# A change to a kernel

A Trainium2 kernel in raw Bass for eight cores. Each change is traced through the code before it is run; then its result is given, and at the end why.

## The inputs

From the reference program:

~~~python
D_MODEL = 1024
BATCH = 8
SEQ = 2048
DEPTH = 2
DEC_BATCH = 128
DEC_SEQ = 1
PAST_LEN = 16384
PAGE_SIZE = 128
N_MIXERS = 2
N_LAYERS_A = (DEPTH + 1) // 2
N_LAYERS_B = DEPTH // 2
D_FF = 2816
CONV_A_WIDTH = 31
CONV_B_WIDTH = 3
RMS_EPS = 1e-6
LN_EPS = 1e-5
FFN_RES_WEIGHT = 0.5
kernel_name = "hybrid_conformer_shortconv_decoder_step"
def setup_inputs(seed: int = 0) -> dict:
    key = jax.random.key(seed)
    ks = iter(jax.random.split(key, 32))
    f32 = jnp.float32
    D = D_MODEL
    def nrm(shape, scale):
        return jax.random.normal(next(ks), shape, f32) * scale
    def gain(shape):
        return 1.0 + 0.02 * jax.random.normal(next(ks), shape, f32)
    return {
        "x_prompt": nrm((BATCH, SEQ, D), 1.0),
        "x_sample": nrm((DEC_BATCH, DEC_SEQ, D), 1.0),
        "state_conv_a": nrm((N_LAYERS_A, DEC_BATCH, CONV_A_WIDTH - 1, D), 1.0),
        "state_conv_b": nrm((N_LAYERS_B, DEC_BATCH, CONV_B_WIDTH - 1, D), 1.0),
        "ffn1_norm": gain((DEPTH, D)),
        "ffn1_w_gate": nrm((DEPTH, D, D_FF), D ** -0.5),
        "ffn1_w_up": nrm((DEPTH, D, D_FF), D ** -0.5),
        "ffn1_w_down": nrm((DEPTH, D_FF, D), D_FF ** -0.5),
        "mix_norm": gain((DEPTH, D)),
        "ffn2_norm": gain((DEPTH, D)),
        "ffn2_w_gate": nrm((DEPTH, D, D_FF), D ** -0.5),
        "ffn2_w_up": nrm((DEPTH, D, D_FF), D ** -0.5),
        "ffn2_w_down": nrm((DEPTH, D_FF, D), D_FF ** -0.5),
        "final_norm": gain((D,)),
        "a_w_pw1": nrm((N_LAYERS_A, D, 2 * D), D ** -0.5),
        "a_b_pw1": nrm((N_LAYERS_A, 2 * D), 0.02),
        "a_w_dw": nrm((N_LAYERS_A, CONV_A_WIDTH, D), CONV_A_WIDTH ** -0.5),
        "a_b_dw": nrm((N_LAYERS_A, D), 0.02),
        "a_ln_g": gain((N_LAYERS_A, D)),
        "a_ln_b": nrm((N_LAYERS_A, D), 0.02),
        "a_w_pw2": nrm((N_LAYERS_A, D, D), D ** -0.5),
        "a_b_pw2": nrm((N_LAYERS_A, D), 0.02),
        "b_w_in": nrm((N_LAYERS_B, D, 3 * D), D ** -0.5),
        "b_w_conv": nrm((N_LAYERS_B, CONV_B_WIDTH, D), CONV_B_WIDTH ** -0.5),
        "b_w_out": nrm((N_LAYERS_B, D, D), D ** -0.5),
    }
~~~

## The kernel

This version passes the check below. Parts that the changes do not touch are left out, as marked.

~~~python
import collections
import contextlib
import numpy as np
import concourse.bass as bass
import concourse.mybir as mybir
from concourse.bass_utils import run_bass_kernel_spmd
F32 = mybir.dt.float32
BF16 = mybir.dt.bfloat16
U8 = mybir.dt.uint8
I16 = mybir.dt.int16
U32 = mybir.dt.uint32
AF = mybir.ActivationFunctionType
# ... lines 13 to 19 left out
TT = SEQ + NSAMP
KC = 8
CA_W = 31
CB_W = 3
TILES = [(0, 412), (412, 412), (824, 412), (1236, 412), (1648, 416)]
NT = len(TILES)
# ... lines 26 to 32 left out
C_MIXN = (16, 24)
# ... lines 34 to 57 left out
HB_W = 2080
O_X = 0
O_XN = O_X + KC * TT * 4
O_HB = O_XN + KC * TT * 2
# ... lines 62 to 65 left out
O_ONES = O_MASK + 64
O_ST = O_ONES + 256
O_RS = O_ST + 4096
O_SQ = O_RS + 4096
O_S = O_SQ + 8192
O_CB = O_S
# ... lines 72 to 83 left out
O_ACCB = max(O_SB + 4096, O_QS + 512)
ARENA = O_ACCB + 1024
class Prog:
# ... lines 87 to 91 left out
    def tick(self, sem, amount):
        self.cnt[sem] = self.cnt.get(sem, 0) + amount
        return (sem, self.cnt[sem])
    def wait(self, eng, tk):
        if tk is None:
            return
        sem, val = tk
        if self.waited[eng].get(sem, 0) >= val:
            return
        self.waited[eng][sem] = val
        self.ops[eng].append(("wait", sem, val))
    def emit(self, eng, fn, waits=(), sem="auto", amount=1):
        for w in waits:
            self.wait(eng, w)
        if sem == "auto":
            sem = "p_" + eng
        tk = None
        if sem is not None:
            tk = self.tick(sem, amount)
        self.ops[eng].append(("op", fn, (sem, amount) if sem is not None else None))
        return tk
def build_program(stop_after=6):
    nc = bass.Bass("TRN2", target_bir_lowering=False)
    P = Prog()
# ... lines 116 to 141 left out
    arena = es.enter_context(nc.sbuf_tensor("arena", [128, ARENA], U8))
    psum = es.enter_context(nc.psum_tensor("ps", [128, 8, 512], F32))
    def view(off, shape, dt):
        isz = 4 if dt in (F32, U32) else 2
        n = int(np.prod(shape))
        v = arena[:, off:off + n * isz].bitcast(dt)
        if len(shape) == 1:
            return v
        if len(shape) == 2:
            return v.rearrange("p (a b) -> p a b", a=shape[0])
        if len(shape) == 3:
            return v.rearrange("p (a b c) -> p a b c", a=shape[0], b=shape[1])
        raise ValueError
    X = view(O_X, [KC, TT], F32)
    XN = view(O_XN, [KC, TT], BF16)
    HB = view(O_HB, [KC, HB_W], BF16)
    WR = view(O_WR, [NSLOT, SLOT_ELEMS], BF16)
    CONST = view(O_CONST, [NCONST], F32)
    ONES = view(O_ONES, [128], BF16)
    ST = view(O_ST, [2, 512], F32)
    RS = view(O_RS, [2, 512], F32)
    SQ = view(O_SQ, [KC, 512], BF16)
# ... lines 164 to 166 left out
    ACCB = view(O_ACCB, [512], BF16)
# ... lines 168 to 179 left out
    SA = view(O_SA, [2, NSAMP, 30], F32)
    SO = view(O_SO, [NSAMP, 30], F32)
# ... lines 182 to 197 left out
    def ccol(c0, n=1):
        return CONST[:, c0:c0 + n]
    class Banks:
# ... lines 201 to 205 left out
        def get(self, n):
            out = []
            for _ in range(n):
                out.append(self.rr)
                self.rr = (self.rr + 1) % self.nrot
            return out
        def stat(self):
            b = 6 + self.srr
            self.srr ^= 1
            return b
        def wait_free(self, b):
            for tk in self.free[b]:
                P.wait("pe", tk)
            self.free[b] = []
        def release(self, b, *tks):
            self.free[b] = [t for t in tks if t is not None]
    PS = Banks()
    def slot_view(slot, shape):
        n = int(np.prod(shape))
        return WR[:, slot, 0:n].rearrange("p (a b) -> p a b", a=shape[0])
    class WRing:
        def __init__(self):
# ... lines 228 to 231 left out
            self.load_tk = {}
            self.cursor = 0
        def plan(self, src, shape, tag):
            self.units.append((src, shape, tag))
        def topup(self):
            while self.next_dma < len(self.units) and self.free_slots:
                v = self.next_dma
# ... lines 239 to 247 stand in the diff
        def acquire(self, tag):
            u = self.cursor
            assert self.units[u][2] == tag, (self.units[u][2], tag)
            self.cursor += 1
            self.topup()
            assert u in self.load_tk, "weight ring exhausted (too many units held)"
            return u, slot_view(self.slot_of[u], self.units[u][1]), self.load_tk[u]
        def release(self, u, tk):
# ... lines 256 to 263 stand in the diff
        return wmat[r0 * 128:(r0 + nrows_chunks) * 128, c0:c0 + width].rearrange("(r p) f -> p r f", p=128)
    def plan_ffn(name, wg, wu, wd):
        for (j0, n) in FFN_GROUPS:
            for jp in range(0, n, 2):
                W.plan(colblock(wg, (j0 + jp) * 128), [KC, 256], name + "g%d" % (j0 + jp))
                W.plan(colblock(wu, (j0 + jp) * 128), [KC, 256], name + "u%d" % (j0 + jp))
            for mp in range(4):
                W.plan(rowblock(wd, j0, n, mp * 256), [n, 256], name + "d%d_%d" % (j0, mp))
    phases = ["ffn1_0", "mixA", "ffn2_0", "ffn1_1", "mixB", "ffn2_1", "final"]
    if stop_after >= 0:
        plan_ffn("f10", w_f1g[0], w_f1u[0], w_f1d[0])
    if stop_after >= 1:
        for cp in range(4):
            W.plan(colblock(w_pw1, cp * 256), [KC, 256], "pw1a%d" % cp)
            W.plan(colblock(w_pw1, 1024 + cp * 256), [KC, 256], "pw1g%d" % cp)
        for mp in range(4):
            W.plan(colblock(w_pw2, mp * 256), [KC, 256], "pw2_%d" % mp)
    if stop_after >= 2:
        plan_ffn("f20", w_f2g[0], w_f2u[0], w_f2d[0])
    if stop_after >= 3:
        plan_ffn("f11", w_f1g[1], w_f1u[1], w_f1d[1])
    if stop_after >= 4:
        for cp in range(4):
            W.plan(colblock(w_bin, 1024 + cp * 256), [KC, 256], "binc%d" % cp)
            W.plan(colblock(w_bin, 2048 + cp * 256), [KC, 256], "binh%d" % cp)
            W.plan(colblock(w_bin, cp * 256), [KC, 256], "binb%d" % cp)
        for mp in range(4):
            W.plan(colblock(w_bout, mp * 256), [KC, 256], "bout%d" % mp)
    if stop_after >= 5:
# ... lines 293 to 299 stand in the diff
    rs_free = [None]
    sq_guard = [None]
    acc_free = [None]
    accb_free = {}
    out_tks = []
    def st_next():
        s = st_rr[0]
        st_rr[0] ^= 1
        return s
# ... lines 309 to 318 stand in the diff
    P.wait("dve", c_tk)
    P.wait("pool", c_tk)
    P.wait("pe", ones_tk)
    class Norm:
        def __init__(self, gcol, final=False):
            self.gcol = gcol
# ... lines 325 to 332 stand in the diff
            self.tail_sq = None
        def sq_chunk(self, ti, m, tk):
            t0, w = TILES[ti]
            split = self.final and ti == NT - 1
            if split and m >= KC - 2:
                a = P.emit("act", (lambda e, m=m, t0=t0, w=w: e.activation(
                    out=HB[:, m, 0:w], in_=X[:, m, t0:t0 + w], func=AF.Square)), waits=[tk])
                self.tail_sq = a
                return
            nr = self.ring.shape[1] - 1
            buf = self.ring[:, 0 if m == 0 else 1 + (m - 1) % nr, :]
            last = m == (KC - 3 if split else KC - 1)
            guard = acc_free[0] if m == 0 else (self.add_tk.get((ti, m - nr)) if m > nr else acc_free[0])
            a = P.emit("act", (lambda e, m=m, t0=t0, w=w, buf=buf: e.activation(
                out=buf[:, 0:w], in_=X[:, m, t0:t0 + w], func=AF.Square)), waits=[tk, guard, sq_free[0], sq_guard[0]])
            self.sq[ti, m] = a
            if m == 0:
                return
            acc = self.ring[:, 0, :]
            accb = self.accb.get(ti, ACCB)
            bfree = accb_free.get(ti in self.accb) if last else None
            self.add_tk[ti, m] = P.emit("pool", (lambda e, w=w, buf=buf, acc=acc, accb=accb, last=last: e.tensor_tensor(
                out=accb[:, 0:w] if last else acc[:, 0:w], in0=acc[:, 0:w], in1=buf[:, 0:w], op=ALU.add)),
                waits=[self.sq[ti, 0], a, self.add_tk.get((ti, m - 1)), bfree])
# ... lines 357 to 392 stand in the diff
            bank, p1 = self.stat.pop(ti)
            a2 = P.emit("act", (lambda e, w=w, bank=bank: e.activation(out=RS[:, 0, 0:w], in_=psum[:, bank, 0:w], func=AF.Ln,
                                                                         scale=1.0 / D, bias=ccol(C_EPS_RMS))),
                        waits=[p1, rs_free[0]])
            P.wait("act", a2)
            self.rs_bank = bank
            self.rs_tk = P.emit("act", (lambda e, w=w, bank=bank: e.activation(
                out=psum[:, bank, 0:w], in_=RS[:, 0, 0:w], func=AF.Exp, scale=-0.5)), waits=[x_tk[ti]])
            rs_free[0] = self.rs_tk
        def apply(self, ti, c):
            t0, w = TILES[ti]
            dst = X if self.final else XN
            d = P.emit("dve", (lambda e, c=c, t0=t0, w=w, dst=dst, gcol=self.gcol, bank=self.rs_bank: e.scalar_tensor_tensor(
                out=dst[:, c, t0:t0 + w], in0=X[:, c, t0:t0 + w], scalar=ccol(gcol + c), in1=psum[:, bank, 0:w],
                op0=ALU.mult, op1=ALU.mult)), waits=[self.rs_tk])
            if self.final and c % 2 == 1:
                out_tks.append(P.emit("sp", (lambda e, c=c, t0=t0, w=w: e.dma_start(
                    out=ydst[:, c - 1:c + 1, t0:t0 + w], in_=X[:, c - 1:c + 1, t0:t0 + w])),
                    waits=[d], sem="out", amount=16))
            if c == KC - 1:
# ... lines 413 to 427 stand in the diff
                nrm.rstd(ti)
            else:
                nrm.apply(ti, c)
                n -= 1
    def need(ti):
        while any(t == ti for (_, t, _) in later):
            pump(1)
    SUM_AT = 3
    NORMAL_ORDER = [(jj, ti) for jj in range(2) for ti in range(NT)]
    FIRST_ORDER = [(0, 0), (0, 1), (1, 0), (1, 1), (0, 2), (1, 2), (0, 3), (1, 3), (0, 4), (1, 4)]
    def tiled_final_stage(emit_item, nxt):
        for ti in range(NT):
            for m in range(KC):
                emit_item(ti, m)
                if nxt is not None:
                    pump(2 if nxt.final else 1)
                    if m == SUM_AT and ti > 0:
# ... lines 445 to 490 stand in the diff
                mm = m % 2
                (b,) = PS.get(1)
                PS.wait_free(b)
                P.wait("pe", h_tk[ti])
                P.wait("pe", lt)
                pk = None
                for jj in range(n):
                    pk = P.emit("pe", (lambda e, jj=jj, mm=mm, t0=t0, w=w, b=b, wdv=wdv, n=n: e.matmul(
                        psum[:, b, 0:w], wdv[:, jj, mm * 128:(mm + 1) * 128], HB[:, jj, t0:t0 + w],
# ... lines 500 to 506 stand in the diff
                last_pe = pk
                if sq is not None:
                    sq.sq_chunk(ti, m, dd)
            if gi < len(FFN_GROUPS) - 1:
                for mp in range(4):
                    ud, wdv, ltd = W.acquire(name + "d%d_%d" % (j0, mp))
                    for mm in range(2):
                        for ti in range(5):
                            down_item(mp * 2 + mm, ti, wdv, ltd)
                    W.release(ud, last_pe)
            else:
                us = [W.acquire(name + "d%d_%d" % (j0, mp)) for mp in range(4)]
                tiled_final_stage(lambda ti, m: down_item(m, ti, us[m // 2][1], us[m // 2][2], nxt), nxt)
# ... lines 520 to 522 left out
    def mixer_a(prev_pe, nxt):
# ... lines 524 to 533 left out
        def relay_store(c, tk):
            vst_free[c % 4] = P.emit("sp", (lambda e, c=c: e.dma_start(
                out=vb[c * 128:(c + 1) * 128, :], in_=VST[:, c % 4, :])), waits=[tk, zp], sem="vs%d" % c, amount=16)
            vb_tk[c] = vst_free[c % 4]
        def relay_load(c):
            vbc = vb[c * 128:(c + 1) * 128, :].rearrange("(g r) (q t) -> q r g t", g=4, q=PH)
            for q in range(PH):
                rl_tk[c] = P.emit("sp", (lambda e, c=c, q=q: e.dma_start(
                    out=V4[32 * q:32 * q + 32, c * 4:c * 4 + 4, VPAD:VW], in_=vbc[q])),
                    waits=[vb_tk[c]], sem="rl%d" % c, amount=16)
# ... lines 544 to 556 left out
        last_pe = None
# ... lines 558 to 561 left out
        def sa_load(c):
            sl = c % 2
            sa_ld[sl] = P.emit("sp", (lambda e, sl=sl, c=c: e.dma_start(
                out=SA[:, sl].rearrange("p s k -> p (s k)"), in_=sA[c * 128:(c + 1) * 128, :])),
                waits=[sa_free[sl]], sem="ld_sa%d" % sl, amount=16)
        def sample_conv(c, vs_tk):
            sl = c % 2
            d0 = P.emit("dve", (lambda e, sl=sl, c=c: e.tensor_tensor(
                out=SO[:, :, :], in0=SA[:, sl], in1=WDW[:, c, 0:30].unsqueeze(1).broadcast_to([128, NSAMP, 30]),
                op=ALU.mult)), waits=[sa_ld[sl], so_free[0]])
# ... lines 572 to 574 left out
            d2 = P.emit("dve", (lambda e, c=c: e.scalar_tensor_tensor(
                out=TB_s, in0=VS[:, c, :], scalar=WDW[:, c, 30:31], in1=TA_s, op0=ALU.mult, op1=ALU.add)), waits=[vs_tk])
            P.wait("dve", d2)
            cs_tk[0] = P.emit("dve", (lambda e, c=c: e.tensor_scalar(
                out=CSB[:, c, :], in0=TB_s, scalar1=ccol(C_BDW + c), scalar2=None, op0=ALU.add)), waits=[])
            a1 = P.emit("act", (lambda e, sl=sl: e.activation(out=SO[:, :, 0:29], in_=SA[:, sl, :, 1:30], func=AF.Copy)),
# ... lines 581 to 583 left out
            o = P.emit("sp", (lambda e, c=c: e.dma_start(out=nas[c * 128:(c + 1) * 128, :],
                                                         in_=SO.rearrange("p s k -> p (s k)"))),
                       waits=[a2], sem="so", amount=16)
            so_free[0] = o
            out_tks.append(o)
# ... lines 589 to 593 left out
            build_taps(i_)
        for cp in range(4):
            ua, wav, lta = W.acquire("pw1a%d" % cp)
            ug, wgv, ltg = W.acquire("pw1g%d" % cp)
            for it_i, (cc, ti) in enumerate(FIRST_ORDER if cp == 0 else NORMAL_ORDER):
                if True:
                    c = cp * 2 + cc
# ... lines 601 to 610 stand in the diff
                    P.wait("pe", ltg)
                    PS.wait_free(bg)
                    for k in range(KC):
                        pk = P.emit("pe", (lambda e, k=k, cc=cc, t0=t0, w=w, bg=bg, wgv=wgv: e.matmul(
                            psum[:, bg, 0:w], wgv[:, k, cc * 128:(cc + 1) * 128], XN[:, k, t0:t0 + w],
                            start=(k == 0), stop=(k == KC - 1))), sem="auto" if k == KC - 1 else None)
                    s = st_next()
                    a = P.emit("act", (lambda e, s=s, w=w, bg=bg, c=c: e.activation(
                        out=ST[:, s, 0:w], in_=psum[:, bg, 0:w], func=AF.Sigmoid, bias=ccol(C_BPW1 + 8 + c), scale=1.0)),
                        waits=[pk, st_free[s]])
                    PS.release(bg, a)
                    wp = w if ti < NT - 1 else LASTP
                    dd = P.emit("dve", (lambda e, s=s, ba=ba, c=c, t0=t0, wp=wp: e.scalar_tensor_tensor(
                        out=VST[:, c % 4, t0:t0 + wp], in0=psum[:, ba, 0:wp], scalar=ccol(C_BPW1 + c), in1=ST[:, s, 0:wp],
                        op0=ALU.add, op1=ALU.mult)), waits=[a, pk, vst_free[c % 4]])
                    if ti > 0:
                        o = ti * PW - 8 - t0
                        v_tk = P.emit("dve", (lambda e, s=s, ba=ba, c=c, o=o, q=ti - 1: e.scalar_tensor_tensor(
                            out=VLAST[:, c, :, q], in0=psum[:, ba, o:o + 8], scalar=ccol(C_BPW1 + c), in1=ST[:, s, o:o + 8],
                            op0=ALU.add, op1=ALU.mult)))
                    if ti == NT - 1:
                        relay_store(c, dd)
                        dd = P.emit("dve", (lambda e, s=s, ba=ba, c=c, wp=wp: e.scalar_tensor_tensor(
                            out=VS[:, c, :], in0=psum[:, ba, wp:wp + NSAMP], scalar=ccol(C_BPW1 + c), in1=ST[:, s, wp:wp + NSAMP],
                            op0=ALU.add, op1=ALU.mult)))
                    elif ti > 0:
                        dd = v_tk
# ... lines 638 to 644 stand in the diff
            W.release(ua, last_pe)
            W.release(ug, last_pe)
        out_tks.append(P.emit("sp", lambda e: e.dma_start(out=nap.rearrange("(c p) k -> p c k", p=128),
                                                         in_=VLAST.rearrange("p c t q -> p c (t q)")[:, :, 2:32]),
                              waits=[v_tk], sem="out", amount=16))
        NITEM = len(items)
        cx_tk = [None] * 5
# ... lines 652 to 665 left out
        def evict(i, b, pk):
# ... lines 667 to 672 left out
            a = P.emit("act", (lambda e, c=c, b=b, i=i: e.activation(
                out=cslot(i), in_=psum[:, b, :], func=AF.Identity, bias=ccol(C_BDW + c), scale=1.0)), waits=w8)
# ... lines 675 to 682 left out
        def stat_mm(i, tk):
# ... lines 684 to 691 left out
            for bk, mv in ((s1b, CBB), (s2b, CQ)):
                for g in range(4):
                    t = P.emit("pe", (lambda e, c=c, r=r, bk=bk, mv=mv, g=g: e.matmul(
                        psum[32 * g:32 * g + 32, bk, :], ONES[:, 0:32], mv[:, r, :],
                        start=(c == 0), stop=(c == KC - 1), tile_position=(0, 32 * g))),
                        sem="auto" if (bk == s2b and g == 3) else None)
            q_free[r] = t
            return t
        def chain_square(w, st_last, banks):
            return P.emit("act", (lambda e, w=w, s1b=banks[0]: e.activation(
                out=MV[:, 0, 0:w], in_=psum[:, s1b, 0:w], func=AF.Square, scale=1.0 / D)), waits=[st_last, mv_free[0]])
        def chain_var(w, a2, banks):
            mv_free[0] = P.emit("dve", (lambda e, w=w, s2b=banks[1]: e.scalar_tensor_tensor(
                out=MV[:, 1, 0:w], in0=psum[:, s2b, 0:w], scalar=1.0 / D, in1=MV[:, 0, 0:w],
                op0=ALU.mult, op1=ALU.subtract)), waits=[a2])
# ... lines 707 to 740 left out
        def sample_mm(tk):
# ... lines 742 to 744 left out
            for bk, mv in zip(banks, (CBB_S, CQ_S)):
                PS.wait_free(bk)
                for c in range(KC):
                    t = P.emit("pe", (lambda e, c=c, bk=bk, mv=mv: e.matmul(
                        psum[:, bk, 0:NSAMP], ONES, mv[:, c, :], start=(c == 0), stop=(c == KC - 1))),
                        sem="auto" if c == KC - 1 else None)
            return banks, t
        def sample_apply(d3, banks):
# ... lines 753 to 755 left out
            z = P.emit("dve", (lambda e, s1b=banks[0]: e.scalar_tensor_tensor(
                out=CSB, in0=psum[:, s1b:s1b + 1, 0:NSAMP].broadcast_to(bc), scalar=-1.0 / D, in1=CSB,
                op0=ALU.mult, op1=ALU.add)), waits=[d3])
# ... lines 759 to 763 left out
            cx_tk[4] = P.emit("act", lambda e: e.activation(out=XN[:, :, SEQ:SEQ + NSAMP], in_=CSB, func=AF.Silu), waits=[z])
        us = [W.acquire("pw2_%d" % mp) for mp in range(4)]
        def pw2_item(ti, m):
            nonlocal last_pe
            t0, w = TILES[ti]
            _, w2v, lt = us[m // 2]
            mm = m % 2
            (b,) = PS.get(1)
            PS.wait_free(b)
            for need in PW2_NEEDS[ti]:
                P.wait("pe", cx_tk[need])
            P.wait("pe", lt)
            pk = None
            for k in range(KC):
                pk = P.emit("pe", (lambda e, k=k, mm=mm, t0=t0, w=w, b=b, w2v=w2v: e.matmul(
                    psum[:, b, 0:w], w2v[:, k, mm * 128:(mm + 1) * 128], XN[:, k, t0:t0 + w],
                    start=(k == 0), stop=(k == KC - 1))), sem="auto" if k == KC - 1 else None)
            last_pe = pk
# ... lines 782 to 788 stand in the diff
                return dd
            return update
        stat_tk = {}
        chain_of = {}
        PS.nrot = 4
        PS.rr = 0
        for sl_ in range(2):
            P.wait("act", st_free[sl_])
        P.wait("act", sq_free[0])
        P.wait("dve", sq_free[0])
# ... lines 799 to 819 left out
        for i, (ti, c) in enumerate(items):
# ... lines 821 to 824 left out
            pk = None
            sl = i % DG_SLOTS
            n = JTAPS[ti]
            for j in range(n):
                for g in range(4):
                    last = (j == n - 1 and g == 3)
                    pk = P.emit("pe", (lambda e, j=j, g=g, c=c, b=b, sl=sl, n=n: e.matmul(
# ... lines 832 to 834 left out
                        sem="auto" if last else None)
            last_pe = pk
# ... lines 837 to 863 left out
        def tail_step(m):
# ... lines 865 to 868 left out
            elif m == 1:
# ... lines 870 to 872 left out
            elif m == 2:
                ln_dve(PH - 1, 2)
            else:
                for c_ in {3: (3,), 4: (4,), 5: (5, 6), 6: (7, 8)}.get(m, ()):
                    ln_dve(PH - 1, c_)
                    ln_act(PH - 1, c_)
        update0()
        sums = {}
# ... lines 881 to 887 stand in the diff
            for m in range(KC):
                pw2_item(ti, m)()
                if nxt is not None:
                    if ti == 1:
                        todo = [(0, c) for c in range(KC)] if m == 0 else []
                    elif ti == 3:
                        todo = [(2 + m // 4, 2 * (m % 4) + j) for j in range(2)]
                    else:
                        todo = [(1 if ti == 2 else ti, m)]
                    for (tt, c) in todo:
                        nxt.sq_chunk(tt, c, x_w[(c, tt)])
# ... lines 899 to 905 left out
        st_free[0] = silu_tk[20]
        st_free[1] = silu_tk[21]
        sq_guard[0] = mv_free[0]
        for (u2, _, _) in us:
# ... lines 910 to 913 left out
    def mixer_b(prev_pe, nxt):
        WCB = CONST[:, C_WCB:C_WCB + KC * CB_W].rearrange("p (c k) -> p c k", c=KC)
        sb_tk = P.emit("sp", lambda e: e.dma_start(out=SBI, in_=sB.rearrange("(c p) s -> p c s", p=128)),
                       waits=[prev_pe], sem="ld_sb", amount=16)
        SBI4 = SBI.rearrange("p c (s k) -> p c s k", k=2)
        SBO4 = SBO.rearrange("p c (s k) -> p c s k", k=2)
        last_pe = None
# ... lines 921 to 927 left out
        TR4 = TR.rearrange("p (q t) -> p q t", q=PH)
        def acquire(kind, cp):
            units[kind, cp] = W.acquire("bin%s%d" % (kind, cp))
        def gemm(kind, c, ti):
            nonlocal last_pe
            t0, w = TILES[ti]
            _, wv, lt = units[kind, c // 2]
# ... lines 935 to 945 stand in the diff
            last_pe = pk
            return bk, pk
        def u_item(c, ti):
            ub = c % 2
            t0, w = TILES[ti]
            wp = w if ti < NT - 1 else LASTP
            bc, pkc = gemm("c", c, ti)
            bh, pkh = gemm("h", c, ti)
            s = st_next()
            a = P.emit("act", (lambda e, s=s, w=w, bc=bc: e.activation(out=ST[:, s, 0:w], in_=psum[:, bc, 0:w], func=AF.Copy)),
                       waits=[pkc, st_free[s]])
            PS.release(bc, a)
            du = P.emit("dve", (lambda e, s=s, ub=ub, bh=bh, t0=t0, wp=wp: e.tensor_tensor(
                out=UR[:, ub, t0:t0 + wp], in0=ST[:, s, 0:wp], in1=psum[:, bh, 0:wp], op=ALU.mult)),
                waits=[a, pkh, u_free[ub]])
            dus = du
            if ti == NT - 1:
                dus = P.emit("dve", (lambda e, s=s, c=c, bh=bh, wp=wp: e.tensor_tensor(
                    out=US[:, c, :], in0=ST[:, s, wp:wp + NSAMP], in1=psum[:, bh, wp:wp + NSAMP], op=ALU.mult)),
# ... lines 965 to 971 stand in the diff
            ub = c % 2
            ubl_tk = P.emit("act", (lambda e, ub=ub, c=c: e.activation(
                out=UBL[:, c, :], in_=UR[:, ub, PW * 3 - 1:SEQ:PW], func=AF.Copy)), waits=[du, sb_tk])
            P.emit("act", (lambda e, c=c: e.activation(out=SBO4[:, c, :, 0], in_=SBI4[:, c, :, 1], func=AF.Copy)),
                   waits=[sb_tk])
            sbo_tk = P.emit("act", (lambda e, c=c: e.activation(out=SBO4[:, c, :, 1], in_=US[:, c, :], func=AF.Copy)),
                            waits=[dus])
        def conv_stage(c, du, dus):
# ... lines 980 to 999 left out
            t2 = P.emit("dve", (lambda e, c=c: e.scalar_tensor_tensor(
                out=TBS, in0=SBI4[:, c, :, 1], scalar=WCB[:, c, 1:2], in1=TAS, op0=ALU.mult, op1=ALU.add)), waits=[a_s])
# ... lines 1002 to 1004 left out
        def y_stage(c):
            for ti, (t0, w) in enumerate(TILES):
                wp = w if ti < NT - 1 else LASTP
                bb, pk = gemm("b", c, ti)
                P.wait("dve", t_tk[c])
                yy = P.emit("dve", (lambda e, c=c, t0=t0, wp=wp, bb=bb: e.tensor_tensor(
                    out=HB[:, c, t0:t0 + wp], in0=TR[:, t0:t0 + wp], in1=psum[:, bb, 0:wp], op=ALU.mult)), waits=[pk])
# ... lines 1012 to 1018 left out
        for cp in range(KC // 2):
            for kind in "chb":
                acquire(kind, cp)
            c0 = 2 * cp
            if cp == 0:
                order = [(0, 0), (0, 1), (0, 2), (1, 0), (1, 1), (0, 3), (1, 2), (0, 4), (1, 3), (1, 4)]
            else:
                order = [(c0 + j, ti) for j in range(2) for ti in range(NT)]
# ... lines 1027 to 1041 left out
        out_tks.append(P.emit("sp", lambda e: e.dma_start(out=nbp.rearrange("(c p) k -> p c k", p=128), in_=UBL),
                              waits=[ubl_tk], sem="out", amount=16))
        out_tks.append(P.emit("sp", lambda e: e.dma_start(out=nbs.rearrange("(c p) s -> p c s", p=128), in_=SBO),
                              waits=[sbo_tk], sem="out", amount=16))
        us = [W.acquire("bout%d" % mp) for mp in range(4)]
        def bout_item(ti, m):
            nonlocal last_pe
            t0, w = TILES[ti]
            _, wov, lt = us[m // 2]
            mm = m % 2
            (b,) = PS.get(1)
            PS.wait_free(b)
            P.wait("pe", xn_tk_b[ti])
            P.wait("pe", lt)
            pk = None
            for k in range(KC):
                pk = P.emit("pe", (lambda e, k=k, mm=mm, t0=t0, w=w, b=b, wov=wov: e.matmul(
                    psum[:, b, 0:w], wov[:, k, mm * 128:(mm + 1) * 128], HB[:, k, t0:t0 + w],
# ... lines 1060 to 1066 stand in the diff
            last_pe = pk
            if nxt is not None:
                nxt.sq_chunk(ti, m, dd)
        tiled_final_stage(bout_item, nxt)
        for (uo, _, _) in us:
            W.release(uo, last_pe)
        return last_pe
    xn_tk_b = [None] * 5
    ydst = yT.rearrange("(c p) t -> p c t", p=128)
    norms = [Norm(C_FFN1N[0]), Norm(C_MIXN[0]), Norm(C_FFN2N[0]), Norm(C_FFN1N[1]), Norm(C_MIXN[1]), Norm(C_FFN2N[1]),
             Norm(C_FINN, final=True)]
# ... lines 1078 to 1097 stand in the diff
        last = mixer_b(last, nx(4))
    if stop_after >= 5:
        last = ffn("f21", nx(5))
    while later:
        pump(KC)
    if stop_after < 6:
        for ti, (t0, w) in enumerate(TILES):
            out_tks.append(P.emit("sp", (lambda e, t0=t0, w=w: e.dma_start(out=ydst[:, :, t0:t0 + w], in_=X[:, :, t0:t0 + w])),
                                  waits=[x_tk[ti]], sem="out", amount=16))
    for sem in ("out", "so"):
        if sem in P.cnt:
            P.wait("sp", (sem, P.cnt[sem]))
    assert W.cursor == len(W.units) and W.next_dma == len(W.units)
# ... lines 1111 to 1134 left out
    with nc.Block() as block:
        @block.tensor
        def _(e):
            replay("pe", e)
        @block.scalar
        def _(e):
            replay("act", e)
        @block.vector
        def _(e):
            replay("dve", e)
        @block.gpsimd
        def _(e):
            replay("pool", e)
        @block.sync
        def _(e):
# ... lines 1150 to 1242 left out
~~~

## The check

Each version is built for the chip and then run in the instruction-level simulator with its race detector on. The run must end, and the outputs must be finite and agree with the reference within bounds. A version can fail by a data race, a semaphore race, a deadlock, NaN or inf, wrong values, a read of memory that it has not written, or a refusal by the build. The simulator fills memory that was never written with NaN and refuses most reads of bytes that still belong to an earlier tile. The race detector takes semaphore waits and drains, with what follows from them, as order. Queue order serves between TensorE's matmuls and transposes, except in the row-tile case below; on another engine it does not order a compute instruction's write after an earlier compute instruction's read, whatever the distance. It also counts as data races, when nothing orders them, two engines on one PSUM bank and 32-partition quadrant, reads included; two matmuls from different row tiles of one tiling mode into one bank and quadrant; and two Pool instructions in which different Q7 cores both read or both write the same 16 partitions, the cores being counted from each operand's start partition. A wait on an engine's compute instruction covers its earlier compute instructions. Most reads of SBUF or PSUM bytes last written under another tensor's name are refused, padding included.

## Change 1, to the kernel above

~~~diff
--- before.py
+++ after.py
@@ -239,9 +239,13 @@
                 slot, ftk = self.free_slots.pop(0)
                 src, shape, _ = self.units[v]
                 dst = slot_view(slot, shape)
-                prio = ld_x[0] if v == 0 else (ld_x[4] if v == 2 else None)
+                gate = []
+                if v == 0:
+                    gate = [ld_x[0, 1]]
+                elif v in (2, 4):
+                    gate = [self.load_tk[v - 2], self.load_tk[v - 1]]
                 tk = P.emit("pool", (lambda e, dst=dst, src=src: e.dma_start(out=dst, in_=src)),
-                            waits=[ftk, prio], sem="w%d" % slot, amount=16)
+                            waits=[ftk] + gate, sem="w%d" % slot, amount=16)
                 self.load_tk[v] = tk
                 self.slot_of[v] = slot
                 self.next_dma += 1
@@ -256,8 +260,8 @@
             self.free_slots.append((self.slot_of[u], tk))
             self.topup()
     W = WRing()
-    ld_x = []
-    x_ld = []
+    ld_x = {}
+    X_PIECES = [4, 4, 1, 1, 1]
     def colblock(wmat, c0, width=256):
         return wmat[:, c0:c0 + width].rearrange("(k p) f -> p k f", p=128)
     def rowblock(wmat, r0, nrows_chunks, c0, width=256):
@@ -293,7 +297,7 @@
         plan_ffn("f21", w_f2g[1], w_f2u[1], w_f2d[1])
     x_tk = [None] * 5
     x_w = {}
-    xn_tk = [None] * 5
+    xn_tk = [[None] * KC for _ in range(NT)]
     st_free = [None, None]
     st_rr = [0]
     sq_free = [None]
@@ -309,10 +313,14 @@
     c_tk = P.emit("sp", lambda e: e.dma_start(out=CONST, in_=consts), sem="ld_c", amount=16)
     xsrc = xT.rearrange("(c p) t -> p c t", p=128)
     for ti, (t0, w) in enumerate(TILES):
-        x_tk[ti] = P.emit("sp", (lambda e, t0=t0, w=w: e.dma_start(out=X[:, :, t0:t0 + w], in_=xsrc[:, :, t0:t0 + w])),
-                          sem="ld_x%d" % ti, amount=16)
-        ld_x.append(x_tk[ti])
-        x_ld.append(x_tk[ti])
+        np_ = KC // X_PIECES[ti]
+        for j in range(X_PIECES[ti]):
+            ld_x[ti, j] = P.emit("sp", (lambda e, t0=t0, w=w, c0=j * np_, c1=(j + 1) * np_: e.dma_start(
+                out=X[:, c0:c1, t0:t0 + w], in_=xsrc[:, c0:c1, t0:t0 + w])),
+                waits=[x_tk[ti - 1] if 0 < ti < NT - 1 else None], sem="ld_x%d_%d" % (ti, j), amount=16)
+            x_tk[ti] = ld_x[ti, j]
+    def x_ld(ti, c):
+        return ld_x[ti, c * X_PIECES[ti] // KC]
     wq_tk = P.emit("sp", lambda e: e.dma_start(out=WQF, in_=wq), sem="ld_wq", amount=16)
     ones_tk = P.emit("dve", lambda e: e.memset(ONES, 1.0))
     P.wait("act", c_tk)
@@ -325,8 +333,6 @@
             self.final = final
             self.stat = {}
             self.sq = {}
-            self.sqbuf = {}
-            self.override = {}
             self.ring = SQF
             self.accb = {}
             self.add_tk = {}
@@ -357,36 +363,40 @@
             if last:
                 acc_free[0] = self.add_tk[ti, m]
                 self.sq[ti] = self.add_tk[ti, m]
-        def part1a(self, ti):
+        def pieces_in(self, ti):
             t0, w = TILES[ti]
-            ob = self.override.get(ti, SQ)
-            a1 = P.emit("act", (lambda e, t0=t0, w=w, ob=ob: e.activation(out=ob[:, :, 0:w], in_=X[:, :, t0:t0 + w], func=AF.Square)),
-                        waits=[x_tk[ti], None if ti in self.override else sq_free[0]])
-            self.sqbuf[ti] = ob
-            self.sq[ti] = a1
+            n = KC // X_PIECES[ti]
+            bank = PS.stat()
+            PS.wait_free(bank)
+            p1 = None
+            for j in range(X_PIECES[ti]):
+                c0 = j * n
+                a = P.emit("act", (lambda e, t0=t0, w=w, c0=c0, n=n: e.activation(
+                    out=SQ[:, c0:c0 + n, 0:w], in_=X[:, c0:c0 + n, t0:t0 + w], func=AF.Square)),
+                    waits=[ld_x[ti, j], sq_free[0]])
+                P.wait("pe", a)
+                for c in range(c0, c0 + n):
+                    p1 = P.emit("pe", (lambda e, c=c, w=w, bank=bank: e.matmul(
+                        psum[:, bank, 0:w], ONES, SQ[:, c, 0:w], start=(c == 0), stop=(c == KC - 1))),
+                        sem="auto" if c == KC - 1 else None)
+            sq_free[0] = p1
+            self.stat[ti] = (bank, p1)
         def part1b(self, ti):
             t0, w = TILES[ti]
             a1 = self.sq.pop(ti)
             bank = PS.stat()
             PS.wait_free(bank)
             P.wait("pe", a1)
-            sqb = self.sqbuf.pop(ti, None)
-            if sqb is not None:
-                cols = [sqb[:, c, 0:w] for c in range(KC)]
-            else:
-                cols = [self.accb.get(ti, ACCB)[:, 0:w]]
-                if self.tail_sq is not None and ti == NT - 1:
-                    P.wait("pe", self.tail_sq)
-                    cols += [HB[:, m, 0:w] for m in (KC - 2, KC - 1)]
+            cols = [self.accb.get(ti, ACCB)[:, 0:w]]
+            if self.tail_sq is not None and ti == NT - 1:
+                P.wait("pe", self.tail_sq)
+                cols += [HB[:, m, 0:w] for m in (KC - 2, KC - 1)]
             p1 = None
             for j, col in enumerate(cols):
                 p1 = P.emit("pe", (lambda e, j=j, w=w, bank=bank, col=col, n=len(cols): e.matmul(
                     psum[:, bank, 0:w], ONES, col, start=(j == 0), stop=(j == n - 1))),
                     sem="auto" if j == len(cols) - 1 else None)
-            if sqb is not None:
-                sq_free[0] = p1
-            else:
-                accb_free[ti in self.accb] = p1
+            accb_free[ti in self.accb] = p1
             self.stat[ti] = (bank, p1)
         def rstd(self, ti):
             t0, w = TILES[ti]
@@ -413,15 +423,17 @@
                 PS.release(self.rs_bank, d)
                 if self.final:
                     x_tk[ti] = d
-                else:
-                    xn_tk[ti] = d
+            if not self.final:
+                xn_tk[ti][c] = d
     later = collections.deque()
     def queue_norm(nrm, ti):
         later.append((nrm, ti, -1))
         for c in range(KC):
             later.append((nrm, ti, c))
-    def pump(n):
+    def pump(n, hold=False):
         while later and n > 0:
+            if hold and later[0][2] < 0:
+                return
             nrm, ti, c = later.popleft()
             if c < 0:
                 nrm.part1b(ti)
@@ -445,46 +457,92 @@
                         queue_norm(nxt, ti - 1)
         if nxt is not None:
             queue_norm(nxt, NT - 1)
-    def ffn(name, nxt):
+    def start_group(acquire, release, products, gate):
+        nrm = norms[0]
+        nrm.ring = view(O_CB, [8, 512], F32)
+        nrm.accb = {2: view(O_RS + 2048, [512], BF16), 3: view(O_RS + 3072, [512], BF16)}
+        nrm.pieces_in(0)
+        nrm.rstd(0)
+        for c in range(KC):
+            nrm.apply(0, c)
+        for jp in (0, 2, 4):
+            acquire(jp)
+        waiting = [products(hj, 0) for hj in (0, 1)]
+        nrm.pieces_in(1)
+        nrm.rstd(1)
+        for c in range(KC):
+            nrm.apply(1, c)
+        for it in waiting:
+            gate(*it)
+        order = [(0, 1), (1, 1), (2, 0), (3, 0), (2, 1), (3, 1), (4, 0), (5, 0), (4, 1), (5, 1)]
+        order += [(hj, 2) for hj in range(6)]
+        order += [(2 * jp + j, ti) for jp in range(3) for ti in (3, 4) for j in range(2)]
+        squares = {2: (2, 0), 3: (2, 4), 7: (3, 0), 8: (3, 4), 11: (4, 0), 12: (4, 4)}
+        sums = {7: 2, 12: 3, 15: 4}
+        for i, (hj, ti) in enumerate(order):
+            gate(*products(hj, ti))
+            if i in squares:
+                tt, c0 = squares[i]
+                for c in range(c0, c0 + 4):
+                    nrm.sq_chunk(tt, c, x_ld(tt, c))
+            pump(4)
+            if i in sums:
+                queue_norm(nrm, sums[i])
+            if (hj, ti) in ((1, 4), (3, 4), (5, 4)):
+                release(hj - 1)
+    def ffn(name, nxt, start=False, hold=3):
         last_pe = None
         for gi, (j0, n) in enumerate(FFN_GROUPS):
             h_tk = [None] * 5
-            for jp in range(0, n, 2):
-                ug, wgv, ltg = W.acquire(name + "g%d" % (j0 + jp))
-                uu, wuv, ltu = W.acquire(name + "u%d" % (j0 + jp))
-                first = (gi == 0 and jp == 0)
-                for it_i, (jj, ti) in enumerate(FIRST_ORDER if first else NORMAL_ORDER):
-                    if True:
-                        hj = jp + jj
-                        t0, w = TILES[ti]
-                        need(ti)
-                        bg, bu = PS.get(2)
-                        P.wait("pe", xn_tk[ti])
-                        P.wait("pe", ltg)
-                        PS.wait_free(bg)
-                        for k in range(KC):
-                            P.emit("pe", (lambda e, k=k, jj=jj, t0=t0, w=w, bg=bg, wgv=wgv: e.matmul(
-                                psum[:, bg, 0:w], wgv[:, k, jj * 128:(jj + 1) * 128], XN[:, k, t0:t0 + w],
-                                start=(k == 0), stop=(k == KC - 1))), sem=None)
-                        P.wait("pe", ltu)
-                        PS.wait_free(bu)
-                        for k in range(KC):
-                            pk = P.emit("pe", (lambda e, k=k, jj=jj, t0=t0, w=w, bu=bu, wuv=wuv: e.matmul(
-                                psum[:, bu, 0:w], wuv[:, k, jj * 128:(jj + 1) * 128], XN[:, k, t0:t0 + w],
-                                start=(k == 0), stop=(k == KC - 1))), sem="auto" if k == KC - 1 else None)
-                        s = st_next()
-                        a = P.emit("act", (lambda e, s=s, w=w, bg=bg: e.activation(out=ST[:, s, 0:w], in_=psum[:, bg, 0:w], func=AF.Silu)),
-                                   waits=[pk, st_free[s]])
-                        dd = P.emit("dve", (lambda e, s=s, w=w, bu=bu, hj=hj, t0=t0: e.tensor_tensor(
-                            out=HB[:, hj, t0:t0 + w], in0=ST[:, s, 0:w], in1=psum[:, bu, 0:w], op=ALU.mult)), waits=[a])
-                        PS.release(bg, a)
-                        PS.release(bu, dd)
-                        st_free[s] = dd
-                        h_tk[ti] = dd if h_tk[ti] is None or dd[1] > h_tk[ti][1] else h_tk[ti]
-                        last_pe = pk
-                        pump(KC if len(later) > 2 * KC else 2)
-                W.release(ug, last_pe)
-                W.release(uu, last_pe)
+            pairs = {}
+            def acquire(jp):
+                pairs[jp] = W.acquire(name + "g%d" % (j0 + jp)), W.acquire(name + "u%d" % (j0 + jp))
+            def release(jp):
+                for (u, _, _) in pairs[jp]:
+                    W.release(u, last_pe)
+            def products(hj, ti):
+                nonlocal last_pe
+                (_, wgv, ltg), (_, wuv, ltu) = pairs[hj - hj % 2]
+                jj = hj % 2
+                t0, w = TILES[ti]
+                need(ti)
+                bg, bu = PS.get(2)
+                P.wait("pe", ltg)
+                PS.wait_free(bg)
+                for k in range(KC):
+                    P.wait("pe", xn_tk[ti][k])
+                    P.emit("pe", (lambda e, k=k, jj=jj, t0=t0, w=w, bg=bg, wgv=wgv: e.matmul(
+                        psum[:, bg, 0:w], wgv[:, k, jj * 128:(jj + 1) * 128], XN[:, k, t0:t0 + w],
+                        start=(k == 0), stop=(k == KC - 1))), sem=None)
+                P.wait("pe", ltu)
+                PS.wait_free(bu)
+                for k in range(KC):
+                    pk = P.emit("pe", (lambda e, k=k, jj=jj, t0=t0, w=w, bu=bu, wuv=wuv: e.matmul(
+                        psum[:, bu, 0:w], wuv[:, k, jj * 128:(jj + 1) * 128], XN[:, k, t0:t0 + w],
+                        start=(k == 0), stop=(k == KC - 1))), sem="auto" if k == KC - 1 else None)
+                last_pe = pk
+                return hj, ti, bg, bu, pk
+            def gate(hj, ti, bg, bu, pk):
+                t0, w = TILES[ti]
+                s = st_next()
+                a = P.emit("act", (lambda e, s=s, w=w, bg=bg: e.activation(out=ST[:, s, 0:w], in_=psum[:, bg, 0:w], func=AF.Silu)),
+                           waits=[pk, st_free[s]])
+                dd = P.emit("dve", (lambda e, s=s, w=w, bu=bu, hj=hj, t0=t0: e.tensor_tensor(
+                    out=HB[:, hj, t0:t0 + w], in0=ST[:, s, 0:w], in1=psum[:, bu, 0:w], op=ALU.mult)), waits=[a])
+                PS.release(bg, a)
+                PS.release(bu, dd)
+                st_free[s] = dd
+                h_tk[ti] = dd
+            if start and gi == 0:
+                start_group(acquire, release, products, gate)
+            else:
+                for jp in range(0, n, 2):
+                    acquire(jp)
+                    first = (gi == 0 and jp == 0)
+                    for it_i, (jj, ti) in enumerate(FIRST_ORDER if first else NORMAL_ORDER):
+                        gate(*products(jp + jj, ti))
+                        pump(2 if it_i < hold else 3, hold=it_i < hold)
+                    release(jp)
             def down_item(m, ti, wdv, lt, sq=None):
                 nonlocal last_pe
                 t0, w = TILES[ti]
@@ -500,7 +558,7 @@
                         start=(jj == 0), stop=(jj == n - 1))), sem="auto" if jj == n - 1 else None)
                 dd = P.emit("dve", (lambda e, m=m, t0=t0, w=w, b=b: e.scalar_tensor_tensor(
                     out=X[:, m, t0:t0 + w], in0=psum[:, b, 0:w], scalar=0.5, in1=X[:, m, t0:t0 + w],
-                    op0=ALU.mult, op1=ALU.add)), waits=[x_w.get((m, ti), x_ld[ti]), pk])
+                    op0=ALU.mult, op1=ALU.add)), waits=[x_w.get((m, ti), x_ld(ti, m)), pk])
                 PS.release(b, dd)
                 x_w[(m, ti)] = dd
                 x_tk[ti] = dd
@@ -601,10 +659,10 @@
                     t0, w = TILES[ti]
                     need(ti)
                     ba, bg = PS.get(2)
-                    P.wait("pe", xn_tk[ti])
                     P.wait("pe", lta)
                     PS.wait_free(ba)
                     for k in range(KC):
+                        P.wait("pe", xn_tk[ti][k])
                         P.emit("pe", (lambda e, k=k, cc=cc, t0=t0, w=w, ba=ba, wav=wav: e.matmul(
                             psum[:, ba, 0:w], wav[:, k, cc * 128:(cc + 1) * 128], XN[:, k, t0:t0 + w],
                             start=(k == 0), stop=(k == KC - 1))), sem=None)
@@ -638,7 +696,7 @@
                     PS.release(ba, dd)
                     st_free[s] = dd
                     last_pe = pk
-                    pump(2)
+                    pump(3, hold=cp == 0 and it_i < 3)
                     if ti == NT - 1:
                         sample_conv(c, dd)
                         relay_load(c)
@@ -782,7 +840,7 @@
             def update():
                 dd = P.emit("dve", (lambda e, m=m, t0=t0, w=w, b=b: e.scalar_tensor_tensor(
                     out=X[:, m, t0:t0 + w], in0=psum[:, b, 0:w], scalar=ccol(C_BPW2 + m), in1=X[:, m, t0:t0 + w],
-                    op0=ALU.add, op1=ALU.add)), waits=[x_w.get((m, ti), x_ld[ti]), pk])
+                    op0=ALU.add, op1=ALU.add)), waits=[x_w.get((m, ti), x_ld(ti, m)), pk])
                 PS.release(b, dd)
                 x_w[(m, ti)] = dd
                 x_tk[ti] = dd
@@ -881,7 +939,7 @@
         if nxt is not None:
             nxt.ring = SQA
             nxt.accb = {0: ACCB0, 2: ACCB0, 4: ACCB0}
-            sums = {(2, 2): 0, (3, 1): 1, (4, 0): 2, (4, 4): 3}
+            sums = {(2, 2): 0, (3, 1): 1, (4, 0): 2, (4, 6): 3}
         for ti in range(1, NT):
             if ti == 3:
                 PS.nrot = 6
@@ -935,11 +993,11 @@
             cc = c % 2
             need(ti)
             (bk,) = PS.get(1)
-            P.wait("pe", xn_tk[ti])
             P.wait("pe", lt)
             PS.wait_free(bk)
             pk = None
             for k in range(KC):
+                P.wait("pe", xn_tk[ti][k])
                 pk = P.emit("pe", (lambda e, k=k, cc=cc, t0=t0, w=w, bk=bk, wv=wv: e.matmul(
                     psum[:, bk, 0:w], wv[:, k, cc * 128:(cc + 1) * 128], XN[:, k, t0:t0 + w],
                     start=(k == 0), stop=(k == KC - 1))), sem="auto" if (k == KC - 1) else None)
@@ -965,7 +1023,7 @@
                     waits=[sb_tk])
             PS.release(bh, dus)
             st_free[s] = dus
-            pump(2)
+            pump(3, hold=c == 0 and ti < 2)
             return du, dus
         def u_states(c, du, dus):
             nonlocal ubl_tk, sbo_tk
@@ -1060,7 +1118,7 @@
                     start=(k == 0), stop=(k == KC - 1))), sem="auto" if k == KC - 1 else None)
             dd = P.emit("dve", (lambda e, m=m, t0=t0, w=w, b=b: e.tensor_tensor(
                 out=X[:, m, t0:t0 + w], in0=psum[:, b, 0:w], in1=X[:, m, t0:t0 + w], op=ALU.add)),
-                waits=[x_w.get((m, ti), x_ld[ti]), pk])
+                waits=[x_w.get((m, ti), x_ld(ti, m)), pk])
             PS.release(b, dd)
             x_w[(m, ti)] = dd
             x_tk[ti] = dd
@@ -1078,20 +1136,12 @@
     def nx(i):
         return norms[i + 1] if i + 1 <= stop_after else None
     last = None
-    for ti_ in (0, 1):
-        norms[0].part1a(ti_)
-        queue_norm(norms[0], ti_)
-        pump(KC)
-    norms[0].override = {3: view(O_CB, [KC, 512], BF16), 4: view(O_CB + 8192, [KC, 512], BF16)}
-    for ti_ in (2, 3, 4):
-        norms[0].part1a(ti_)
-        queue_norm(norms[0], ti_)
     if stop_after >= 0:
-        last = ffn("f10", nx(0))
+        last = ffn("f10", nx(0), start=True)
     if stop_after >= 1:
         last = mixer_a(last, nx(1))
     if stop_after >= 2:
-        last = ffn("f20", nx(2))
+        last = ffn("f20", nx(2), hold=6)
     if stop_after >= 3:
         last = ffn("f11", nx(3))
     if stop_after >= 4:
~~~

### Trace

1. Diff, in order.
- `topup`: unit 0 is gated on `ld_x[0, 1]`, units 2 and 4 on the two loads before them.
- `ld_x` becomes a dict, `X_PIECES = [4,4,1,1,1]`, `x_ld` a function, `xn_tk` a 5x8 table.
- X loads: 11 DMAs on semaphores `ld_x{ti}_{j}`, with tiles 1 to 3 waiting for the tile before.
- `Norm`: `part1a`, `override` and `sqbuf` go; `pieces_in` is new (SQ, stat banks 6/7); `part1b` reads only accb columns.
- `apply` stores one tick per chunk; `pump` gains `hold`.
- `start_group`: ring at O_CB, accb for tiles 2 and 3 in the upper half of RS.
- `ffn` is split into `acquire`, `release`, `products`, `gate`.
- The mixers take chunk waits, pump rates change, sum 3 moves to (4,6), and the old startup block is removed.

2. X loads. For ti=0, np_=2: four pieces cover chunks 0-1, 2-3, 4-5, 6-7, and each semaphore reaches 16 once. For ti=1, `x_tk[ti - 1]` is `ld_x[0,3]`. For ti=4 no wait is taken. `x_ld(ti, c)` gives `c * 4 // 8`, so c=5 gives piece 2, and with one piece always 0. Those indices match the pieces. The SP waits concern only loads already issued.

3. Weight gates. Can Pool wait on something behind itself? The first `topup` runs in `acquire(0)`, after `ld_x` is filled. Unit 0 waits for an SP load, unit 2 for units 0 and 1, unit 4 for units 2 and 3, all issued earlier on Pool. No cycle arises. Holding three pairs needs six slots; NSLOT is in left-out lines, although mixer B already holds the three bin kinds and final stages hold four units. It cannot be decided from the print.

4. `pieces_in(0)`. Bank 6. ScalarE squares each piece after `ld_x[0,j]`; PE waits `a` before each pair of matmuls; start at c=0, stop at c=7. `pieces_in(1)` takes bank 7, and its squares overwrite SQ with `waits=[ld_x[ti, j], sq_free[0]]`, where `sq_free[0]` is tile 0's final matmul. That closes the SQ reuse.
Does DVE's `apply` see all four X pieces when it waits only `rs_tk`? The Exp behind `rs_tk` follows ScalarE's waits on all four piece semaphores, so the order is transitive. RS[:,0] is guarded by `rs_free[0]` and by `P.wait("act", a2)`.

5. The deferred gates. `products(0,0)` takes banks 0,1 and `products(1,0)` banks 2,3. The stat group for tile 1 is in bank 7, so it touches none. PE runs stat 0, the two products, stat 1. The products wait on weights and `xn_tk[0][k]`; neither depends on tile 1. ScalarE's Ln for tile 1 waits for PE; DVE's applies for tile 1 wait for the Exp; then the gates run. Nothing in the chain loops back. The next `products(0,1)` takes 4,5, and `products(1,1)` takes 0,1 with both releases set by `gate(0,0)`. `st_next` has moved into `gate`, so slots and `st_free` stay paired.

6. Start order by index: 0 (0,1), 1 (1,1), 2 (2,0), 3 (3,0), 7 (5,0), 8 (4,1), 9 (5,1), 10-15 tile 2, 16 (0,3), 17 (1,3), 18 (0,4), 19 (1,4), to 27 (5,4). Tile 2 squares are emitted at 2 and 3 and queued at 7; the stat and four applies come at 8, four more at 9; its first use is at 10. Tile 3 squares are at 7 and 8, queued at 12. Tile 4's are at 11 and 12, queued at 15. The `pump(4)` calls drain the rest before use. Each `sq.pop(ti)` finds its entry. Releases occur at (1,4), (3,4), (5,4) with keys 0, 2, 4 and the current `last_pe`, after the pair's last product. FFN_GROUPS is left out; six, eight and eight would sum to 22, and the hard-coded six is not contradicted by a printed line.

7. New ring. `view(O_CB, [8, 512], F32)` is 16384 bytes, exactly the two 8192-byte overrides of the old code, so the arena region is the same. nr=7, so m=1..7 take slots 1..7 and m=0 slot 0. Tile 3's squares at index 7 reuse those slots: the guard is `acc_free[0]`, tile 2's last add, which waited on every earlier add. Pool's adds chain through `add_tk`, in-place on the accumulator with aligned partitions. Who orders mixer A's later writes to O_CB? Pool's last add is waited for by PE in `part1b`, and later writers wait on later PE ticks such as `prev_pe`.

8. The accb buffers. RS is 4096 bytes; tile 2 takes 2048-3071, tile 3 takes 3072-4095, while `rstd` uses only 0-2047. Tile 3's last add is emitted at index 8 before `part1b(2)`, so `accb_free` has no tick for key True yet. Is that a race? The two tiles have different bytes, so none is needed. Tile 4 uses ACCB alone; norm 1's first write to ACCB waits `accb_free[False]`, set by `part1b(4)`.

9. Chunk ticks. Each of the k matmuls waits `xn_tk[ti][k]` before its read; the second product of the item follows all eight on PE. Down items overwrite X on DVE, where queue order does not order a write after an earlier read. Their wait `pk` comes after PE has waited `h_tk[ti]` and all eight chunk ticks, so the applies are complete. `h_tk[ti] = dd` takes the newest DVE tick each time, so the dropped maximum changes nothing.

10. `hold`. With it the pump stops at a pending sum; `need(ti)` calls `pump(1)` without hold and so always progresses. In f20, hold=6 leaves items 0-5 of FIRST_ORDER; item 6 is (0,3), after which `pump(3)` without hold runs the pending sum, tile 4's. Sum 3, moved to (4,6), reads ACCB, last written for tile 3. Tile 4 writes ACCB0 after tile 2's sum, queued at (4,0) as before. The next ACCB writer comes only in f20's final stage, after the drain. Mixer A and mixer B drain all tiles in their first pair.

11. Removed code. `part1a` also carried waits on `x_tk` and `sq_free`; `sq_chunk` takes `x_ld(tt, c)` and `sq_free[0]`, and `rstd` keeps `x_tk[ti]`. Removing `sqb` leaves `sq_free` set in `pieces_in` alone, which the SQF ring of norm 1 waits for. Every printed use of `xn_tk` and `x_ld` has its new form.

12. Weighing. No fault follows from the printed lines. The riskiest new access is the F32 ring at O_CB reused across tiles 2, 3 and 4 under Pool adds; `guard = acc_free[0]` closes it. What remains open is NSLOT and FFN_GROUPS, both left out. The forecast is that the version passes.

Verdict before the run: it passes the check (chance of passing: 85 in 100).

### Result

The version passed the check. It also gave the right result on a Trainium2 chip.

## Why change 1 passed

A near version failed with a data race:

~~~text
RaceCondition: Single-core race (core 0)
WRITE(arena) without proper synchronization with prior op READ(arena) which is PE instruction #193, but this WRITE is only synchronized with PE instructions through #192.
Prior Instruction I-244 :  PE Matmult wait:S[p_pool]>=7 out=[dt.float32@ps_set+3072:[[4096, 128], [1, 412]]] in=[dt.bfloat16@arena_set+105696:[[106208, 128], [1, 412]], dt.bfloat16@arena_set+81504:[[106208, 128], [1, 128]]] start_tensor_calc=True stop_tensor_calc=True tile_size=(128, 128) tile_position=(0, 0)  update:S[p_pe]++1
[cut]
~~~

From that version to this one:

~~~diff
--- before.py
+++ after.py
@@ -461,4 +461,5 @@
         nrm = norms[0]
         nrm.ring = view(O_CB, [8, 512], F32)
+        nrm.accb = {2: view(O_RS + 2048, [512], BF16), 3: view(O_RS + 3072, [512], BF16)}
         nrm.pieces_in(0)
         nrm.rstd(0)
~~~

The weak place is the bf16 sum buffer of the first norm. In `start_group`, tile 3's squares and adds are emitted at indices 7 and 8. Tile 2's sum is queued at the end of index 7 and emitted by the `pump(4)` of index 8, after tile 3's last add. That add takes `bfree = accb_free.get(ti in self.accb) if last else None` before `part1b(2)` has stored a tick, so no wait covers tile 2's matmul.

`nrm.accb = {2: view(O_RS + 2048, [512], BF16), 3: view(O_RS + 3072, [512], BF16)}` makes the missing wait harmless. Tile 2 uses bytes 2048 to 3071 of RS, tile 3 uses 3072 to 4095, and `rstd` uses 0 to 2047. Tile 4 is then the only user of ACCB in this norm.

The near version lacks only that line, so all three tiles fall back to `ACCB`. I-244 waits for `p_pool` 7, the seven adds of one tile, and writes element 3072, bank 6, the third stat bank taken. It is tile 2's sum. The message does not name the write; it is likely tile 3's last add. The deciding rule, in the message, is that a write needs an order after the other engine's read.

The trace in hindsight. The forecast was right. Step 8 decided it: it saw that tile 3's last add precedes `part1b(2)`, that no tick exists yet, and that different bytes make one needless. Step 12 ranks the O_CB ring above this place, though the near run broke at the sum buffer.

Step 1 is false in "`part1b` reads only accb columns": on the final norm's last tile it also reads `HB[:, m, 0:w]` for chunks 6 and 7.

Steps 3 and 6 rested on the left-out NSLOT and FFN_GROUPS, and step 7 on unprinted later writers of O_CB. The pass settles that six slots could be held and that the group of six fits.

To carry over. When sums are issued later than the squares of the next tile, check for each shared sum buffer whether the reader's tick has been stored before the next writer looks it up; if not, give the tiles different bytes or issue the sum before that writer.
